# A change to a kernel

A Trainium2 kernel in Tile. Each change is traced through the code before it is run; then its result is given, and at the end why.

## The inputs

From the reference program:

~~~python
D_MODEL = 1024
BATCH = 1
SEQ = 256
DEPTH = 1
GDN_HEADS = 8
GDN_DK = 128
GDN_DV = 128
GDN_CONV = 4
GDN_CHUNK = 64
MLA_HEADS = 8
MLA_Q_RANK = 384
MLA_KV_RANK = 256
MLA_NOPE = 128
MLA_ROPE = 64
MLA_V = 128
ROPE_THETA = 10000.0
Q_BLOCK = 128
D_FF = 2816
FFN_CONV = 3
EPS = 1e-6
SPLIT_SIZES = (
    3 * GDN_HEADS * GDN_DK if GDN_DK == GDN_DV else 2 * GDN_HEADS * GDN_DK + GDN_HEADS * GDN_DV,
    GDN_HEADS * GDN_DV,
    GDN_HEADS,
    GDN_HEADS,
    MLA_Q_RANK,
    MLA_KV_RANK,
    MLA_ROPE,
    D_MODEL,
    D_MODEL,
)
D_IN = sum(SPLIT_SIZES)
SSD_EXPAND = 2
SSD_D_INNER = SSD_EXPAND * D_MODEL
SSD_HEAD_DIM = 64
SSD_N_HEADS = SSD_D_INNER // SSD_HEAD_DIM
SSD_N_GROUPS = 4
SSD_D_STATE = 128
SSD_CONV = 4
SSD_CHUNK = 128
SSD_CONV_DIM = SSD_D_INNER + 2 * SSD_N_GROUPS * SSD_D_STATE
ATT_HEAD_DIM = 64
ATT_N_HEADS = D_MODEL // ATT_HEAD_DIM
ATT_N_KV = 4
ATT_WINDOW = 128
ATT_BLOCK = 128
ATT_SCALE = ATT_HEAD_DIM ** -0.5
ROPE_THETA_2 = 500000.0
def setup_inputs(seed=0):
    out = dict(first_inputs(seed))
    for name, value in second_inputs(seed + 1).items():
        if name != "x":
            out[name + "_2"] = value
    return out
def setup_inputs(seed=0):
    import zlib
    import numpy as np
    out = dict(_drawn_inputs(seed))
    spreads = {}
    factors = {'mla_q_norm_g': 5.277,
     'mla_kv_norm_g': 2.962,
     'conv_b_2': 3.19,
     'ssd_norm_g_2': 3.843,
     'q_norm_g_2': 7.802,
     'k_norm_g_2': 8.0,
     'sinks_2': 52.976,
     'norm2_g_2': 2.867,
     'b_router_group_2': 7.979,
     'b_router_expert_2': 5.308}
    for name, (base, spread) in spreads.items():
        noise = np.random.default_rng([zlib.crc32(name.encode()), seed]).standard_normal(out[name].shape)
        drawn = base * np.exp(spread * noise) if base else spread * noise
        out[name] = __import__('jax').numpy.asarray(drawn.astype(out[name].dtype))
    for name, factor in factors.items():
        out[name] = (out[name] * factor).astype(out[name].dtype)
    return out
~~~

## The kernel

This version passes the check below. Parts that the changes do not touch are left out, as marked.

~~~python
# ... lines 1 to 5 stand in the diff
from concourse import mybir
from concourse._compat import with_exitstack
F = mybir.dt.float32
R = mybir.dt.float32r
I32 = mybir.dt.int32
AF = mybir.ActivationFunctionType
OP = mybir.AluOpType
AX = mybir.AxisListType
PSUM = bass.MemoryType.PSUM
EPS = 1e-6
BIG = -float(2.0 ** 100)
MAGIC = float(0x5F3759DF)
def _consts():
    p = np.arange(128)
    f32 = np.float32
    parts = {}
    parts["ident"] = np.eye(128, dtype=f32)
    parts["tri"] = (p[:, None] <= p[None, :]).astype(f32)
    parts["stri"] = (p[:, None] < p[None, :]).astype(f32)
    parts["ones"] = np.ones((128, 128), f32)
    negt = np.where(p[:, None] > p[None, :], f32(BIG), f32(0)).astype(f32)
    parts["negt"] = negt
    parts["negc"] = negt.T
    parts["negp"] = np.where(p[None, :] <= p[:, None], f32(BIG), f32(0)).astype(f32)
    lev = []
    for s in (1, 2, 4, 8, 16, 32, 64):
        j, i = p[:, None], p[None, :]
        lev.append(((i // (2 * s) == j // (2 * s)) & (i % (2 * s) >= s) & (j % (2 * s) < s)).astype(f32))
    parts["lev"] = np.concatenate(lev, axis=1)
    perm = np.zeros((128, 128), f32)
    perm[(p // 64) * 64 + (p % 64 + 32) % 64, p] = 1.0
    parts["perm"] = perm
    inv = (10000.0 ** (-np.arange(32, dtype=f32) / f32(32))).astype(f32)
    ang = (np.arange(256, dtype=f32)[None, :] * inv[p % 32][:, None]).astype(f32)
    parts["cos"] = np.cos(ang).astype(f32)
    parts["sin"] = (np.sin(ang) * np.where(p % 64 < 32, -1.0, 1.0)[:, None]).astype(f32)
    invf = (500000.0 ** (-np.arange(0, 16, 2, dtype=f32) / f32(16))).astype(f32)
    parts["invf"] = np.tile(invf[None, :], (128, 1))
    parts["iota"] = np.tile(np.arange(32, dtype=f32)[None, :], (128, 1))
    fold = np.zeros((128, 64), f32)
    fold[p, (p // 64) * 32 + p % 32] = 1.0
    parts["fold"] = fold
    parts["iota64"] = np.tile(np.arange(64, dtype=f32)[None, :], (128, 1))
    parts["sel"] = ((p[:, None] % 32 == np.arange(32)[None, :]) & (p[:, None] < 64)).astype(f32)
    parts["desc"] = np.tile((8 - np.arange(8, dtype=f32))[None, :], (128, 1))
    return parts
_C = _consts()
_SETS = {
    "consts": ("ident", "tri", "stri", "ones", "invf", "iota", "fold", "iota64", "sel", "desc"),
    "consts1": ("lev", "perm", "cos", "sin"),
# ... lines 56 to 61 stand in the diff
        self.dbg = dbg or {}
        self.flip = 0
    def pools(self):
        tc, e = self.tc, self.ctx.enter_context
# ... lines 66 to 72 stand in the diff
        c, b = next((c, b) for c, b in ((32, 26), (128, 5), (256, 4)) if w <= c)
        return self.tp.tile([128, c], dt, name=name, tag=f"t{c}", bufs=b)[:, :w]
    def G(self, tag, bufs, name=None, dt=F):
        return self.ph.tile([128, 512], dt, name=name or tag, tag=tag, bufs=bufs)[:, :]
# ... lines 77 to 83 stand in the diff
        self.nc.sync.dma_start(t, self.a[key])
        at = 0
        for k in _SETS[key]:
            w = _C[k].shape[1]
            self.c[k] = t[:, at:at + w]
            at += w
    def dump(self, key, ap, sl=None):
        if key in self.dbg:
            d = self.dbg[key]
            self.nc.sync.dma_start(d if sl is None else sl(d), ap)
    def rsqrt(self, v, n, name="rs"):
        nc = self.nc
        y, t = self.T(n, name), self.T(n, name + "t")
        nc.vector.tensor_scalar(y.bitcast(I32), v.bitcast(I32), -0.5, MAGIC, op0=OP.mult, op1=OP.add)
        for _ in range(3):
            nc.vector.scalar_tensor_tensor(t, y, -0.5, y, op0=OP.mult, op1=OP.mult)
            nc.vector.tensor_tensor(t, t, v, op=OP.mult)
            nc.vector.scalar_tensor_tensor(y, t, 1.5, y, op0=OP.add, op1=OP.mult)
        return y
    def rstd(self, ssq, n, scale, eps=EPS, name="rs"):
        v = self.T(n, name + "v")
        self.nc.vector.tensor_scalar(v, ssq, scale, eps, op0=OP.mult, op1=OP.add)
        return self.rsqrt(v, n, name)
    def softplus(self, x, n):
# ... lines 108 to 110 left out
        nc.scalar.activation(e, m, AF.Exp, scale=-1.0)
        nc.vector.tensor_scalar(s, e, 2.0, None, op0=OP.add)
        nc.vector.reciprocal(s, s)
        nc.vector.tensor_tensor(s, s, e, op=OP.mult)
        nc.vector.tensor_tensor(s2, s, s, op=OP.mult)
        nc.vector.tensor_scalar(p, s2, 1.0 / 15, 1.0 / 13, op0=OP.mult, op1=OP.add)
        for d in (11, 9, 7, 5, 3, 1):
            nc.vector.tensor_tensor(p, p, s2, op=OP.mult)
            nc.vector.tensor_scalar(p, p, 1.0 / d, None, op0=OP.add)
# ... lines 120 to 126 stand in the diff
        raw = raw[:, :n].rearrange("p (a b) -> p a b", a=a)
        self.nc.sync.dma_start(raw, src)
        return raw
    def parts(self, w):
        nc = self.nc
        _, a, b = w.shape
        out = []
        for nm in ("whi", "wlo"):
            t = self.wp.tile([128, 1024], R, name=nm, tag=nm, bufs=self.NHL)
            out.append(t[:, :a * b].rearrange("p (a b) -> p a b", a=a))
        nc.scalar.activation(out[0], w, AF.Copy)
        nc.vector.tensor_tensor(out[1], w, out[0].bitcast(F), op=OP.subtract)
        return out
    def parts4(self, w):
        nc = self.nc
        _, a, b, c = w.shape
        out = []
        for nm in ("whi", "wlo"):
            t = self.wp.tile([128, 1024], R, name=nm, tag=nm, bufs=self.NHL)
            out.append(t[:, :a * b * c].rearrange("p (a b c) -> p a b c", a=a, b=b))
        nc.scalar.activation(out[0], w, AF.Copy)
        nc.vector.tensor_tensor(out[1], w, out[0].bitcast(F), op=OP.subtract)
        return [t.rearrange("p a b c -> p a (b c)") for t in out]
    def split(self, src, hi, lo, scale=None):
        nc = self.nc
        if scale is None:
            nc.scalar.activation(hi, src, AF.Copy)
            nc.vector.tensor_tensor(lo, src, hi.bitcast(F), op=OP.subtract)
        else:
            nc.scalar.activation(hi, src, AF.Copy, scale=scale)
            nc.vector.scalar_tensor_tensor(lo, src, scale, hi.bitcast(F), op0=OP.mult, op1=OP.subtract)
    def mm3(self, out, a, b, first, last):
        mm = self.nc.tensor.matmul
        mm(out, a[0], b[0], start=first, stop=False)
        mm(out, a[0], b[1], start=False, stop=False)
        mm(out, a[1], b[0], start=False, stop=last)
    def feat(self, out, w, x, m=128):
        nk = w[0].shape[1]
        for k in range(nk):
            self.mm3(out, (w[0][:, k, :], w[1][:, k, :]), (x[0][:, k, :], x[1][:, k, :]), k == 0, k == nk - 1)
    def feat2(self, w, x, name="mm"):
        p = self.bank(name)
        for j in range(2):
            self.feat(p[:, j * 256:j * 256 + 256], self.parts(w[:, :, j * 128:j * 128 + 128]), x)
        return p
    def setup(self):
# ... lines 173 to 175 left out
        with self.tc.tile_pool(name="c0", bufs=1) as c0:
# ... lines 177 to 183 left out
        def rows(name, items):
            t = self.T(128, name)
            at, off = 0, {}
# ... lines 187 to 190 left out
            pt = self.bank()
            nc.tensor.transpose(pt[:, :at], t[:at, :], self.c["ident"][:at, :at])
            o = self.cst.tile([128, 128], F, name=name + "T")
# ... lines 194 to 240 left out
    def norm_t(self, x, g, name):
        nc = self.nc
        rs = self.row_rstd(x, name)
        hi, lo = self.U8(name + "hi", R), self.U8(name + "lo", R)
# ... lines 245 to 276 left out
        nc.vector.scalar_tensor_tensor(out if out is not None else y, t, 1.0, y, op0=OP.add, op1=OP.mult)
    def gdn_scalars(self, h):
        nc, a = self.nc, self.a
        w = self.fetch(a["w_in"][0].rearrange("(k p) n -> p k n", p=128)[:, :, 4096:4112], 8, 16)
        p = self.bank("mm")
        self.feat(p[:16, :256], self.parts(w), h)
        ab = self.T(256, "ab")
        nc.vector.tensor_copy(ab[:16, :], p[:16, :256])
        pt = self.bank()
        for t in range(2):
            nc.tensor.transpose(pt[:, t * 16:t * 16 + 16], ab[:16, t * 128:t * 128 + 128], self.c["ident"][:16, :16])
        ptv = pt[:, :32].rearrange("p (t c) -> p t c", t=2)
        x = self.T(16, "dx").rearrange("p (t h) -> p t h", t=2)
        bias = self.b["gdn_dt_bias"][:, None, :].to_broadcast([128, 2, 8])
        nc.vector.tensor_tensor(x, ptv[:, :, 0:8], bias, op=OP.add)
        bt = self.gs.tile([128, 2, 8], F, name="beta")
        nc.scalar.activation(bt, ptv[:, :, 8:16], AF.Tanh, scale=0.5)
        nc.vector.tensor_scalar(bt, bt, 0.5, 0.5, op0=OP.mult, op1=OP.add)
        sp = self.softplus(x.rearrange("p t h -> p (t h)"), 16)
        ea = self.T(8, "ea")
        nc.scalar.activation(ea, self.b["gdn_a_log"], AF.Exp)
        gl = self.gs.tile([128, 2, 8], F, name="glog")
        nc.vector.scalar_tensor_tensor(gl, sp.rearrange("p (t h) -> p t h", t=2), -1.0,
                                       ea[:, None, :].to_broadcast([128, 2, 8]), op0=OP.mult, op1=OP.mult)
        pc = self.bank()
        glf = gl.rearrange("p t h -> p (t h)")
        nc.tensor.matmul(pc[:, 0:16], self.c["tri"], glf, start=True, stop=True)
        nc.tensor.matmul(pc[:, 16:32], self.c["ones"], glf, start=True, stop=True)
        gc = self.gs.tile([128, 2, 8], F, name="gcum")
        ng = self.gs.tile([128, 2, 8], F, name="ngcum")
        eg = self.gs.tile([128, 2, 8], F, name="eg")
        kd = self.gs.tile([128, 2, 8], F, name="kd")
        gcf = gc.rearrange("p t h -> p (t h)")
        nc.vector.tensor_copy(gcf, pc[:, 0:16])
        nc.vector.tensor_scalar(ng, gc, -1.0, None, op0=OP.mult)
        nc.scalar.activation(eg, gc, AF.Exp)
        nc.vector.tensor_tensor(kd.rearrange("p t h -> p (t h)"), pc[:, 16:32], gcf, op=OP.subtract)
        nc.scalar.activation(kd, kd, AF.Exp)
        self.gd = dict(beta=bt, glog=gl, ng=ng, eg=eg, kd=kd)
        self.dump("glog", gl)
        self.dump("beta", bt)
    def gdn_proj(self, h, g):
        nc = self.nc
        win = self.a["w_in"][0].rearrange("(k p) n -> p k n", p=128)
        out = []
        for i in range(4):
            p = self.feat2(self.fetch(win[:, :, i * 1024 + g * 256:i * 1024 + g * 256 + 256], 8, 256), h)
            y = self.G("pr", 8)
            if i < 3:
                n0 = i * 8 + g * 2
                self.conv2(p, y, [[self.v["qkvw"][:, k * 24 + n:k * 24 + n + 1] for k in (3, 2, 1, 0)]
                                  for n in (n0, n0 + 1)])
                self.silu_half(y, 512)
            else:
                t = self.T(512, "th")
                nc.scalar.activation(t, p, AF.Tanh, scale=0.5)
                nc.vector.scalar_tensor_tensor(y, t, 1.0, p, op0=OP.add, op1=OP.mult)
            out.append(y)
        return out
    def gdn_group(self, g, proj):
        nc, c, mm = self.nc, self.c, self.nc.tensor.matmul
        qT, kT, vT, gate = proj
# ... lines 339 to 356 left out
        rs = self.rstd(ssq, 8, 1.0, name="grs")
# ... lines 358 to 426 left out
        for hh in range(2):
# ... lines 428 to 433 left out
        for hh in range(2):
            w, s = ws[:, hh * 256:hh * 256 + 128], ws[:, hh * 256 + 128:hh * 256 + 256]
            u = 2 * hh + 1
            mm(wS[:, hh * 256:hh * 256 + 128], w, s, start=True, stop=True)
            mm(wS[:, hh * 256 + 128:hh * 256 + 256], qT[:, sl(u)], s, start=True, stop=True)
# ... lines 439 to 442 left out
        for hh in range(2):
            nc.scalar.activation(qs[:, hh * 128:hh * 128 + 128], wSv[:, hh, 1, :], AF.Copy,
                                 scale=col(gd["eg"], 2 * hh + 1))
        po = self.bank()
        for u in U:
            mm(po[:, sl(u)], aT[:, sl(u)], uu[:, sl(u)], start=True, stop=True)
        o = self.G("gd", self.NGD, "oo")
        ov = o.rearrange("p (h t d) -> p h t d", h=2, t=2)
        pov = po.rearrange("p (h t d) -> p h t d", h=2, t=2)
        nc.scalar.activation(ov[:, :, 0, :], pov[:, :, 0, :], AF.Copy)
        nc.vector.tensor_tensor(ov[:, :, 1, :], pov[:, :, 1, :], qs.rearrange("p (h d) -> p h d", h=2), op=OP.add)
        sq = self.T(4, "sq")
        nc.vector.tensor_scalar(sq, rs[:, 0:4], 128.0 ** -0.5, None, op0=OP.mult)
        oq = self.T(4, "oq")
        for u in U:
            nc.scalar.activation(junk[:, sl(u)], o[:, sl(u)], AF.Square, scale=sq[:, u:u + 1],
                                 accum_out=oq[:, u:u + 1])
        ro = self.rstd(oq, 4, 1.0 / 128, name="ors")
        nc.vector.tensor_tensor(ro, ro, sq, op=OP.mult)
        on = self.G("gd", self.NGD, "on")
        nc.vector.tensor_tensor(u3(on), u3(o), bc4(ro), op=OP.mult)
# ... lines 464 to 473 stand in the diff
        nc.vector.tensor_reduce(nm[:, 1:2], p[:, 128:384], axis=AX.X, op=OP.max)
        if sink is not None:
            nc.vector.tensor_scalar(nm, nm, scale, sink, op0=OP.mult, op1=OP.max)
# ... lines 477 to 483 stand in the diff
                             accum_out=sm[:, 1:2])
        if sink is not None:
            es = self.T(2, "es")
            nc.scalar.activation(es, nm, AF.Exp, bias=sink)
            nc.vector.tensor_tensor(sm, sm, es, op=OP.add)
# ... lines 489 to 499 stand in the diff
        win = self.a["w_in"][0].rearrange("(k p) n -> p k n", p=128)
        raw = []
        for i in range(3):
            cols = 256 if i < 2 else 192
            w = self.fetch(win[:, :, 4112 + i * 256:4112 + i * 256 + cols], 8, cols)
            y = self.T(512, "lat")
            if i < 2:
                nc.scalar.activation(y, self.feat2(w, h), AF.Copy)
            else:
                p = self.bank("mm")
                self.feat(p[:, 0:256], self.parts(w[:, :, 0:128]), h)
                self.feat(p[0:64, 256:512], self.parts(w[:, :, 128:192]), h)
                nc.scalar.activation(y[:, 0:256], p[:, 0:256], AF.Copy)
                kp = self.T(256, "kp")
                nc.vector.tensor_copy(kp[0:64, :], p[0:64, 256:512])
                nc.vector.tensor_copy(kp[64:128, :], p[0:64, 256:512])
                self.kpe = self.ml.tile([128, 256], F, name="kpe")
                self.rope1(kp, self.kpe)
            raw.append(y)
        at = lambda i: raw[i // 2][:, (i % 2) * 256:(i % 2) * 256 + 256]
        pn = self.bank()
        for i in range(5):
            sq = self.T(256, "lsq")
            nc.scalar.activation(sq, at(i), AF.Square)
            o = pn[:, 0:256] if i < 3 else pn[:, 256:512]
            nc.tensor.matmul(o, c["ones"], sq, start=i in (0, 3), stop=i in (2, 4))
        v = self.T(512, "lv")
# ... lines 527 to 572 stand in the diff
            for k in range(2):
# ... lines 574 to 584 stand in the diff
            mm(ps[:, 0:128], qn[:, q0], kn[:, q0], start=True, stop=False)
            mm(ps[:, 0:128], qpe[r, 0:128], self.kpe[r, 0:128], start=False, stop=False)
            mm(ps[:, 0:128], self.identr, self.negcr, start=False, stop=True)
# ... lines 588 to 604 stand in the diff
        nc.scalar.activation(t, self.feat2(self.fetch(wbr[:, :, c0 + j * 256:c0 + j * 256 + 256], 8, 256), h),
                             AF.Tanh, scale=0.5)
        py = self.bank("mm")
        ws = [self.fetch(w[:, k0:k0 + 8, j * 256:j * 256 + 256], 8, 256) for k0 in range(0, nk, 8)]
        for i in range(2):
            for k0 in range(0, nk, 8):
                wt = self.parts(ws[k0 // 8][:, :, i * 128:i * 128 + 128])
                for k in range(8):
                    K = k0 + k
                    xk = x[0][K // 8][:, K % 8, :], x[1][K // 8][:, K % 8, :]
                    self.mm3(py[:, i * 256:i * 256 + 256], (wt[0][:, k, :], wt[1][:, k, :]), xk, K == 0, K == nk - 1)
        return t, py
    def merge_first(self, h, wbr, first):
        acc = self.U8("acc")
        for j in range(4):
            t, py = self.branch(h, wbr, *first, j)
            self.nc.vector.scalar_tensor_tensor(acc[:, 2 * j:2 * j + 2, :].rearrange("p a b -> p (a b)"), t, 1.0, py,
                                                op0=OP.add, op1=OP.mult)
        return acc
    def merge(self, x, h, wbr, acc, second, wout):
        nc = self.nc
        out = self.accum()
        late = None
        for j in range(4):
            if callable(second):
                t = second(j)
            else:
                t, py = self.branch(h, wbr, *second, j)
                nc.vector.scalar_tensor_tensor(t, t, 1.0, py, op0=OP.add, op1=OP.mult)
            nc.vector.tensor_tensor(t, t, acc[:, 2 * j:2 * j + 2, :].rearrange("p a b -> p (a b)"), op=OP.add)
            m = self.T(512, "mhi", R), self.T(512, "mlo", R)
            self.split(t, *m)
            if late:
                late()
            late = (lambda j, m: lambda: self.accum_mm(out, m, self.fetch(wout[:, 2 * j:2 * j + 2, :], 2, 1024),
                                                       j == 0, j == 3))(j, m)
# ... lines 641 to 647 stand in the diff
            for t in range(2):
                s = slice(k * 256 + t * 128, k * 256 + t * 128 + 128)
                for n in range(2):
                    c = slice(n * 512, n * 512 + 512)
                    self.mm3(out[2 * t + n], (m[0][:, s], m[1][:, s]), (wt[0][:, 0, c], wt[1][:, 0, c]),
                             first and k == 0, last and k == 1)
    def accum_add(self, x, out, scale):
        for i in range(4):
            xv = x[:, i // 2, (i % 2) * 512:(i % 2) * 512 + 512]
            self.nc.vector.scalar_tensor_tensor(xv, out[i], scale, xv, op0=OP.mult, op1=OP.add)
    def block1(self):
        tc, a = self.tc, self.a
# ... lines 660 to 695 stand in the diff
    def ffn(self, x, h):
        nc = self.nc
        w = self.a["w_up"][0].rearrange("(k p) n -> p k n", p=128)
        wd = self.a["w_down"][0].rearrange("(k p) n -> p k n", p=128)
        out = self.accum()
        late = None
        for j in range(11):
            ys = []
            for s in range(2):
                c0 = s * 2816 + j * 256
                p = self.feat2(self.fetch(w[:, :, c0:c0 + 256], 8, 256), h)
# ... lines 707 to 709 left out
                ys.append(y)
            self.silu_half(ys[0], 512)
            nc.gpsimd.tensor_tensor(ys[0], ys[0], ys[1], op=OP.mult)
            m = self.T(512, "mhi", R), self.T(512, "mlo", R)
            self.split(ys[0], *m)
            if late:
                late()
            late = (lambda j, m: lambda: self.accum_mm(out, m, self.fetch(wd[:, 2 * j:2 * j + 2, :], 2, 1024),
                                                       j == 0, j == 10))(j, m)
        late()
        self.accum_add(x, out, 1.0)
# ... lines 721 to 728 left out
    def final_norm(self, x):
        g = self.brow2("norm_final_g")
        rs = self.row_rstd(x, "nf")
# ... lines 732 to 737 left out
    def ssd_scalars(self, h):
# ... lines 739 to 744 left out
        pt = self.bank()
# ... lines 746 to 778 left out
    def ssd_group(self, h, g):
        nc, c, mm, sd = self.nc, self.c, self.nc.tensor.matmul, self.sd
# ... lines 781 to 783 left out
        for i in range(3):
            if i < 2:
                wt = self.fetch(w[:, :, 2048 + g * 512 + i * 256:2048 + g * 512 + i * 256 + 256], 8, 256)
                ns = (4 * g + 2 * i, 4 * g + 2 * i + 1)
            else:
                wt = self.wp.tile([128, 2048], F, name="raw", tag="raw", bufs=self.NRAW)
                wt = wt.rearrange("p (k n) -> p k n", k=8)
                for j in range(2):
                    c0 = 4096 + j * 512 + g * 128
# ... lines 793 to 829 left out
        cb = bc[:, 128:384]
# ... lines 831 to 841 left out
        yb = [self.bank(), self.bank()]
# ... lines 843 to 869 left out
        rs = self.rstd(ssq, 2, 1.0 / 2048, name="zrs")
        nc.vector.tensor_scalar(rs, rs, 0.5, None, op0=OP.mult)
# ... lines 872 to 891 left out
    def ssd_out(self, g, so, acc):
        nc = self.nc
        w = self.a["w_ssd_out_2"][0].rearrange("(k p) n -> p k n", p=128)
        for half in range(2):
            raw = self.fetch(w[:, 4 * g:4 * g + 4, half * 512:half * 512 + 512], 4, 512)
            for j in range(2):
                wt = self.parts(raw[:, :, j * 256:j * 256 + 256])
# ... lines 899 to 910 left out
    def tokmm(self, x, w, nk, n0, n, kstep, evac):
        banks = [self.bank("mm") for _ in range(2)]
        for k0 in range(0, nk, kstep):
            kk = min(kstep, nk - k0)
            raw = self.fetch(w[:, k0:k0 + kk, n0:n0 + n], kk, n)
            for k1 in range(0, kk, 2):
                wt = self.parts(raw[:, k1:k1 + 2, :])
# ... lines 918 to 954 left out
    def head_norm(self, p, nh, g, out, t):
# ... lines 956 to 962 left out
        rs = self.rstd(ssq, nh, 1.0 / 64, name="hrs")
# ... lines 964 to 975 left out
    def swa_kv(self, h):
        nc = self.nc
        self.vv = self.gs.tile([128, 2, 256], F, name="vv2")
# ... lines 979 to 996 left out
    def swa_q(self, h, n):
# ... lines 998 to 1005 left out
        for j in range(2):
# ... lines 1007 to 1013 left out
            out.append(o)
        return out
    def swa_pair(self, qT, hp):
        nc, mm = self.nc, self.nc.tensor.matmul
        g = hp // 2
        po = self.bank()
        for i in range(2):
            r = slice(i * 64, i * 64 + 64)
            ps = self.bank()
            mm(ps[:, 0:128], qT[r, 0:128], self.kT[r, g, 0:128], start=True, stop=False)
            mm(ps[:, 0:128], self.identr, self.negcr, start=False, stop=True)
            mm(ps[:, 128:384], qT[r, 128:256], self.kT[r, g, 0:256], start=True, stop=False)
            mm(ps[:, 128:256], self.identr, self.negpr, start=False, stop=False)
            mm(ps[:, 256:384], self.identr, self.negcr, start=False, stop=True)
            hd = 2 * hp + i
            eT = self.attend(ps, 64.0 ** -0.5, self.b["sinks_2"][:, hd:hd + 1])
            mm(po[0:64, i * 256:i * 256 + 256], self.vv[:, 0, g * 64:g * 64 + 64], eT[:, 0:256], start=True, stop=False)
            mm(po[0:64, i * 256 + 128:i * 256 + 256], self.vv[:, 1, g * 64:g * 64 + 64], eT[:, 256:384],
               start=False, stop=True)
        for i in range(2):
            r = slice(i * 64, i * 64 + 64)
            self.split(po[0:64, i * 256:i * 256 + 256], self.ao[0][r, hp, :], self.ao[1][r, hp, :])
        if "swa" in self.dbg:
            o = self.T(256, "dbw")
            for i in range(2):
                nc.vector.tensor_copy(o[i * 64:i * 64 + 64, :], po[0:64, i * 256:i * 256 + 256])
            self.dump("swa", o, lambda d: d[:, hp * 256:hp * 256 + 256])
    def block2(self, x):
# ... lines 1042 to 1049 stand in the diff
            self.gs = es.enter_context(tc.tile_pool(name="gs2", bufs=1))
            self.rope2()
            self.ssd_scalars(h)
            self.swa_kv(h)
            self.ao = self.U8("aohi", R), self.U8("aolo", R)
            ys = self.U8("yssd")
            late = None
            for g in range(4):
# ... lines 1058 to 1060 left out
                if late:
                    self.ssd_out(*late)
                late = (g, so, ys)
# ... lines 1064 to 1066 left out
            self.ssd_out(*late)
            acc = self.merge_first(h, self.win2(), (7712, wt("w_attn_out_2"), ([self.ao[0]], [self.ao[1]]), 8))
            def second(j):
                c0 = 6688 + j * 256
                t = self.T(512, "mt")
                nc.scalar.activation(t, self.feat2(self.fetch(self.win2()[:, :, c0:c0 + 256], 8, 256), h),
                                     AF.Tanh, scale=0.5)
# ... lines 1074 to 1076 left out
            self.merge(x, h, None, acc, second, wt("w_out_2"))
            self.dump("x4", x)
    def h2_parts(self, x):
        nc = self.nc
        g = self.brow2("norm2_g_2")
        rs = self.row_rstd(x, "n4")
        v = lambda t: t.rearrange("p (t a) b -> p t (a b)", t=2)
        hi, lo = v(self.U8("h2hi", R)), v(self.U8("h2lo", R))
# ... lines 1085 to 1117 left out
    def route(self, hT):
        nc, c, mm = self.nc, self.c, self.nc.tensor.matmul
# ... lines 1120 to 1163 left out
        A = self.T(128, "rA")
# ... lines 1165 to 1188 left out
        nc, mm = self.nc, self.nc.tensor.matmul
# ... lines 1190 to 1217 left out
        raw = self.ph.tile([128, 2048], F, name="raw2", tag="raw2", bufs=self.NRAW2)
        raw = raw.rearrange("p (a b) -> p a b", a=a)
        self.nc.sync.dma_start(raw, src)
        return raw
    def moe(self, x, h2):
        nc, a, c, mm = self.nc, self.a, self.c, self.nc.tensor.matmul
# ... lines 1224 to 1228 left out
        gathered, zs, py = {}, {}, {}
        ring = [0]
        def up(n):
            zz = self.T(512, "zz")
            for i in range(2):
                e = 2 * n + i
                pz = self.bank("mm")
                for k0 in range(0, 8, 4):
                    if k0 == 0:
                        raw = self.wp.tile([128, 2048], F, name="raw", tag="raw", bufs=self.NRAW)
                    else:
                        raw = self.ph.tile([128, 2048], F, name="raw2", tag="raw2", bufs=self.NRAW2)
                    raw = raw.rearrange("p (k s n) -> p k s n", k=4, s=2)
                    nc.sync.dma_start(raw[:, :, 0, :], wg[e][:, k0:k0 + 4, :])
                    nc.sync.dma_start(raw[:, :, 1, :], wu[e][:, k0:k0 + 4, :])
                    rv = raw.rearrange("p k s n -> p k (s n)")
                    for k1 in range(0, 4, 2):
                        wt = self.parts(rv[:, k1:k1 + 2, :])
# ... lines 1247 to 1253 left out
        def down(n):
# ... lines 1255 to 1266 left out
            for i in range(2):
                j = 2 * pr + i
                hi, lo = pads[:, j, 0], pads[:, j, 1]
                o = slice(j * 32, j * 32 + 32)
                self.split(hv[:, :, i * 32:i * 32 + 32], hi[:, :, o], lo[:, :, o])
                raw = (self.fetch if i else self.fetch2)(wd[2 * n + i], 2, 1024)
                for k in range(2):
                    wt = self.parts(raw[:, k:k + 1, :])
# ... lines 1275 to 1305 left out
    def overflow(self, x, h2):
        nc, a, c, mm = self.nc, self.a, self.c, self.nc.tensor.matmul
# ... lines 1308 to 1315 left out
        with tc.For_i(0, n) as _:
            nc.vector.tensor_scalar(base, base, 32.0, None, op0=OP.add)
            nc.vector.memset(ecnt, 0.0)
            with tc.For_i(0, 64) as e:
                raw = [self.wp.tile([128, 2048], F, name="raw", tag="raw", bufs=self.NRAW) for _ in range(3)]
# ... lines 1321 to 1350 left out
                for s in range(2):
                    for k in range(8):
                        mm(pz[:32, s * 256:s * 256 + 256], xT[:, k * 32:k * 32 + 32],
                           raw[s][:, k * 256:k * 256 + 256], start=k == 0, stop=k == 7)
                th = self.T(256, "xth")
                nc.scalar.activation(th[:32, :], pz[:32, 0:256], AF.Tanh, scale=0.5)
# ... lines 1357 to 1363 left out
                ps = self.bank()
                for t in range(2):
                    nc.tensor.transpose(ps[:32, t * 128:t * 128 + 128], SW[:, t * 32:t * 32 + 32], c["ident"])
                SWT = self.T(256, "xST")
                nc.vector.tensor_copy(SWT[:32, :], ps[:32, :256])
                for m in range(2):
                    py = self.bank()
                    for k in range(2):
                        mm(py[:32, :], hT[:, k * 32:k * 32 + 32],
                           raw[2][:, k * 1024 + m * 512:k * 1024 + m * 512 + 512], start=k == 0, stop=k == 1)
                    y = self.T(512, "xy")
                    nc.vector.tensor_copy(y[:32, :], py[:32, :])
                    for t in range(2):
                        po = self.bank()
                        mm(po, SWT[:32, t * 128:t * 128 + 128], y[:32, :], start=True, stop=True)
                        xv = x[:, t, m * 512:m * 512 + 512]
                        nc.vector.tensor_tensor(xv, xv, po, op=OP.add)
    def block3(self, x):
# ... lines 1382 to 1389 stand in the diff
            self.moe(x, h2)
            self.overflow(x, h2)
            self.nc.sync.dma_start(self.a["out"][0].rearrange("(t p) d -> p t d", p=128), x)
_NAMES = (
    "x", "norm_mix_g", "w_in", "conv_qkv_w", "gdn_a_log", "gdn_dt_bias", "gdn_norm_g", "mla_q_norm_g", "w_uq",
    "mla_kv_norm_g", "w_ukv", "w_o_gdn", "w_o_mla", "w_out", "norm_ffn_g", "w_up", "conv_ffn_w", "w_down",
# ... lines 1396 to 1401 left out
def tile_two_blocks(ctx: ExitStack, tc: tile.TileContext, aps):
# ... lines 1403 to 1408 left out
def kernel(**inputs):
    import concourse.bacc as bacc
    from concourse.bass_utils import run_bass_kernel_spmd
# ... lines 1412 to 1421 left out
~~~

## The check

Each version is built for the chip and then run in the instruction-level simulator with its race detector on. The run must end, and the outputs must be finite and agree with the reference within bounds. A version can fail by a data race, a semaphore race, a deadlock, NaN or inf, wrong values, a read of memory that it has not written, or a refusal by the build. The simulator fills memory that was never written with NaN and refuses most reads of bytes that still belong to an earlier tile. Tile gives a tile its slot at its first write; tiles of one tag take their slots in the order in which the code first writes them, while other ready work may be reordered; a deadlock over slots is found when the kernel is built.

## Change 1, to the kernel above

~~~diff
--- before.py
+++ after.py
@@ -1,5 +1,5 @@
 import math
-from contextlib import ExitStack
+from contextlib import ExitStack, contextmanager
 import numpy as np
 import concourse.bass as bass
 import concourse.tile as tile
@@ -56,6 +56,9 @@
     "consts0": ("negt", "negc", "negp"),
 }
 _CARR = {s: np.ascontiguousarray(np.concatenate([_C[k] for k in ks], axis=1)) for s, ks in _SETS.items()}
+PLAN1 = "G0 P1 L0 M0 A0 M1 A1 P2 ob0 G1 M2 A2 ob1 M3 A3 oa0 P3 G2 ob2 gb0 gb1 gb2 gb3 ob3 oa1 G3 cb0 ga0 ga1 ga2 ga3 oa2 oa3"
+def pair(t, j):
+    return t[:, 2 * j:2 * j + 2, :].rearrange("p a b -> p (a b)")
 class Kern:
     def __init__(self, ctx, tc, aps, dbg=None):
         self.ctx, self.tc, self.nc, self.a = ctx, tc, tc.nc, aps
@@ -66,7 +69,21 @@
         self.cst = e(tc.tile_pool(name="cst", bufs=1))
         self.tp = e(tc.tile_pool(name="tp", bufs=1))
         self.wp = e(tc.tile_pool(name="wp", bufs=1))
-        self.ps = e(tc.tile_pool(name="ps", bufs=1, space=PSUM))
+    def phase(self, es, name, n512, banks):
+        e, tc = es.enter_context, self.tc
+        self.ph = e(tc.tile_pool(name=name, bufs=1))
+        self.ps = e(tc.tile_pool(name=name + "ps", bufs=1, space=PSUM))
+        self.n512, self.banks = n512, banks
+    def streams(self, *names):
+        at = self.tc.cur_priority
+        self.rank = {n: at + 20000 * i for i, n in enumerate(names)}
+        self.tc.cur_priority = at + 20000 * len(names)
+    @contextmanager
+    def on(self, name):
+        tc = self.tc
+        keep, tc.cur_priority = tc.cur_priority, self.rank[name]
+        yield
+        self.rank[name], tc.cur_priority = tc.cur_priority, keep
     def T(self, w, name, dt=F):
         if w > 256:
             return self.ph.tile([128, 512], dt, name=name, tag="t512", bufs=self.n512)[:, :w]
@@ -77,7 +94,7 @@
     def U8(self, name, dt=F):
         return self.tp.tile([128, 8, 256], dt, name=name, tag="u8", bufs=7)
     def bank(self, name="sm"):
-        return self.ps.tile([128, 512], F, name=name, tag=name, bufs={"mm": 3, "sm": 5}[name])
+        return self.ps.tile([128, 512], F, name=name, tag=name, bufs=self.banks[name])
     def consts(self, key, pool):
         n = _CARR[key].shape[1]
         t = pool.tile([128, n], F, name=key)
@@ -120,7 +137,7 @@
         nc.vector.scalar_tensor_tensor(p, p, 2.0, s, op0=OP.mult, op1=OP.mult)
         nc.vector.scalar_tensor_tensor(p, x, 0.0, p, op0=OP.max, op1=OP.add)
         return p
-    NRAW, NHL = 5, 3
+    NRAW, NHL = 4, 3
     def fetch(self, src, a, b):
         n = a * b
         raw = self.wp.tile([128, 2048], F, name="raw", tag="raw", bufs=self.NRAW)
@@ -464,10 +481,11 @@
         pt = turned(on)
         of = self.G("gd", self.NGD, "of")
         nc.vector.scalar_tensor_tensor(of, pt, self.v["gdn"], gate, op0=OP.mult, op1=OP.mult)
-        f = lambda t: t[:, 2 * g:2 * g + 2, :].rearrange("p h t -> p (h t)")
-        self.split(of, f(self.oa[0]), f(self.oa[1]))
+        out = self.T(512, "ofhi", R), self.T(512, "oflo", R)
+        self.split(of, *out)
         self.dump("o_a", of, lambda d: d[:, g * 512:g * 512 + 512])
-    def attend(self, p, scale, sink=None):
+        return out
+    def attend(self, p, scale, sink=None, bank="sm"):
         nc = self.nc
         nm = self.T(2, "nm")
         nc.vector.tensor_reduce(nm[:, 0:1], p[:, 0:128], axis=AX.X, op=OP.max)
@@ -477,7 +495,7 @@
             nc.vector.tensor_scalar(nm, nm, -1.0, None, op0=OP.mult)
         else:
             nc.vector.tensor_scalar(nm, nm, -scale, None, op0=OP.mult)
-        e = self.T(512, "pe")
+        e = self.ph.tile([128, 384], F, name="pe", tag="pe", bufs=3)
         sm = self.T(2, "sm")
         nc.scalar.activation(e[:, 0:128], p[:, 0:128], AF.Exp, scale=scale, bias=nm[:, 0:1], accum_out=sm[:, 0:1])
         nc.scalar.activation(e[:, 128:384], p[:, 128:384], AF.Exp, scale=scale, bias=nm[:, 1:2],
@@ -489,11 +507,11 @@
         nc.vector.reciprocal(sm, sm)
         nc.vector.tensor_scalar(e[:, 0:128], e[:, 0:128], sm[:, 0:1], None, op0=OP.mult)
         nc.vector.tensor_scalar(e[:, 128:384], e[:, 128:384], sm[:, 1:2], None, op0=OP.mult)
-        pt = self.bank()
+        pt = self.bank(bank)
         for i in range(3):
             nc.tensor.transpose(pt[:, i * 128:i * 128 + 128], e[:, i * 128:i * 128 + 128], self.c["ident"])
-        eT = self.T(512, "pT")
-        nc.scalar.activation(eT[:, :384], pt[:, :384], AF.Copy)
+        eT = self.ph.tile([128, 384], F, name="pT", tag="pe", bufs=3)
+        nc.scalar.activation(eT, pt[:, :384], AF.Copy)
         return eT
     def mla_latent(self, h):
         nc, c = self.nc, self.c
@@ -527,46 +545,48 @@
         nc.vector.tensor_scalar(v[:, 0:256], pn[:, 0:256], 1.0 / 384, EPS, op0=OP.mult, op1=OP.add)
         nc.vector.tensor_scalar(v[:, 256:512], pn[:, 256:512], 1.0 / 256, EPS, op0=OP.mult, op1=OP.add)
         rs = self.rsqrt(v, 512, "lrs")
-        hi = self.ml.tile([128, 5, 256], R, name="lathi")
-        lo = self.ml.tile([128, 5, 256], R, name="latlo")
+        a8 = self.U8("lata", R)
+        b2 = self.ml.tile([128, 2, 256], R, name="latb")
+        hi = [a8[:, i, :] for i in range(5)]
+        lo = [a8[:, 5 + i, :] for i in range(3)] + [b2[:, i, :] for i in range(2)]
         for i in range(5):
             g = self.v["gq"][:, i:i + 1] if i < 3 else self.v["gkv"][:, i - 3:i - 2]
             r = rs[:, 0:256] if i < 3 else rs[:, 256:512]
             nc.vector.scalar_tensor_tensor(at(i), at(i), g, r, op0=OP.mult, op1=OP.mult)
-            self.split(at(i), hi[:, i, :], lo[:, i, :])
-        self.lat = (hi, lo)
-    def rope1(self, x, out):
-        nc = self.nc
-        p = self.bank()
+            self.split(at(i), hi[i], lo[i])
+        self.latq = a8[:, 0:3, :], a8[:, 5:8, :]
+        self.latkv = a8[:, 3:5, :], b2
+    def rope1(self, x, out, bank="sm"):
+        nc = self.nc
+        p = self.bank(bank)
         nc.tensor.matmul(p[:, :256], self.c["perm"], x, start=True, stop=True)
         t = self.T(256, "rp")
         nc.vector.tensor_tensor(t, p[:, :256], self.c["sin"], op=OP.mult)
         nc.vector.tensor_tensor(out, x, self.c["cos"], op=OP.mult)
         nc.vector.tensor_tensor(out, out, t, op=OP.add)
-    def mla_pair(self, g, wkv):
-        nc, mm = self.nc, self.nc.tensor.matmul
-        hi, lo = self.lat
+    def mla_proj(self, g):
+        nc = self.nc
+        xq, xkv = self.latq, self.latkv
+        tile = lambda n, w: self.ph.tile([128, 512], F, name=n, tag="aq", bufs=self.NAQ)[:, :w]
         wuq = self.a["w_uq"][0].rearrange("(k p) n -> p k n", p=128)
         rv = self.fetch(wuq[:, :, g * 384:g * 384 + 384], 3, 384).rearrange("p k (h c) -> p k h c", h=2)
-        xq = (hi[:, 0:3, :], lo[:, 0:3, :])
-        xkv = (hi[:, 3:5, :], lo[:, 3:5, :])
         p = self.bank("mm")
         for j in range(2):
             self.feat(p[:, j * 256:j * 256 + 256], self.parts(rv[:, :, j, 0:128]), xq)
-        qn = self.T(512, "qn")
+        qn = tile("qn", 512)
         nc.scalar.activation(qn, p, AF.Copy)
         p = self.bank("mm")
-        wpe = self.parts4(rv[:, :, :, 128:192])
-        self.feat(p[:, 0:256], wpe, xq)
+        self.feat(p[:, 0:256], self.parts4(rv[:, :, :, 128:192]), xq)
         qp = self.T(256, "qp")
         nc.scalar.activation(qp, p[:, 0:256], AF.Copy)
         qpe = self.T(256, "qpe")
-        self.rope1(qp, qpe)
-        wkv = self.parts(wkv)
+        self.rope1(qp, qpe, "mm")
+        w = self.a["w_ukv"][0].rearrange("(k p) n -> p k n", p=128)
+        wkv = self.parts(self.fetch(w[:, :, g * 512:g * 512 + 512], 2, 512))
         p = self.bank("mm")
         for j in range(2):
             self.feat(p[:, j * 256:j * 256 + 256], [x[:, :, j * 256:j * 256 + 128] for x in wkv], xkv)
-        kn = self.T(512, "kn")
+        kn = tile("kn", 512)
         nc.scalar.activation(kn, p, AF.Copy)
         p = self.bank("mm")
         for t in range(2):
@@ -574,11 +594,14 @@
                 wv = [x[:, k, :].rearrange("p (h s c) -> p h s c", h=2, s=2)[:, :, 1, :] for x in wkv]
                 xs = [x[:, k, t * 128:t * 128 + 128] for x in xkv]
                 self.mm3(p[:, t * 256:t * 256 + 256], xs, wv, k == 0, k == 1)
-        vv = self.T(512, "vv")
+        vv = tile("vv", 512)
         nc.scalar.activation(vv, p, AF.Copy)
-        po = self.bank()
+        return qn, qpe, kn, vv
+    def mla_attn(self, g, qn, qpe, kn, vv):
+        nc, mm = self.nc, self.nc.tensor.matmul
+        out = [self.ph.tile([128, 512], R, name=n, tag="ob", bufs=2) for n in ("obhi", "oblo")]
         for hh in range(2):
-            ps = self.bank()
+            ps = self.bank("at")
             q0, q1 = slice(hh * 256, hh * 256 + 128), slice(hh * 256 + 128, hh * 256 + 256)
             ka = slice(hh * 256, hh * 256 + 256)
             r = slice(hh * 64, hh * 64 + 64)
@@ -588,17 +611,53 @@
             mm(ps[:, 128:384], qn[:, q1], kn[:, ka], start=True, stop=False)
             mm(ps[:, 128:384], qpe[r, 128:256], self.kpe[r, 0:256], start=False, stop=False)
             mm(ps[:, 256:384], self.identr, self.negcr, start=False, stop=True)
-            eT = self.attend(ps, 192.0 ** -0.5)
-            o = po[:, hh * 256:hh * 256 + 256]
-            mm(o, vv[:, hh * 128:hh * 128 + 128], eT[:, 0:256], start=True, stop=False)
-            mm(po[:, hh * 256 + 128:hh * 256 + 256], vv[:, 256 + hh * 128:256 + hh * 128 + 128], eT[:, 256:384],
-               start=False, stop=True)
-        f = lambda t: t[:, 2 * g:2 * g + 2, :].rearrange("p h t -> p (h t)")
-        self.split(po, f(self.ob[0]), f(self.ob[1]))
-        if "o_b" in self.dbg:
-            o = self.T(512, "dbo")
-            nc.vector.tensor_copy(o, po)
-            self.dump("o_b", o, lambda d: d[:, g * 512:g * 512 + 512])
+            eT = self.attend(ps, 192.0 ** -0.5, bank="at")
+            po = self.bank("at")
+            mm(po[:, 0:256], vv[:, hh * 128:hh * 128 + 128], eT[:, 0:256], start=True, stop=False)
+            mm(po[:, 128:256], vv[:, 256 + hh * 128:256 + hh * 128 + 128], eT[:, 256:384], start=False, stop=True)
+            self.split(po[:, 0:256], out[0][:, ka], out[1][:, ka])
+            if "o_b" in self.dbg:
+                o = self.T(256, "dbo")
+                nc.vector.tensor_copy(o, po[:, 0:256])
+                self.dump("o_b", o, lambda d: d[:, g * 512 + hh * 256:g * 512 + hh * 256 + 256])
+        return out
+    def gate(self, h, wbr, c0, dst, js=range(4)):
+        for j in js:
+            p = self.feat2(self.fetch(wbr[:, :, c0 + j * 256:c0 + j * 256 + 256], 8, 256), h)
+            self.nc.scalar.activation(pair(dst, j), p, AF.Tanh, scale=0.5)
+    def out_part(self, w, g, o, acc):
+        raw = self.fetch(w[:, 2 * g:2 * g + 2, :], 2, 1024)
+        for j in range(4):
+            if j % 2 == 0:
+                wt = self.parts(raw[:, :, j * 256:j * 256 + 512])
+            p = self.bank("mm")
+            for i in range(2):
+                c = slice((j % 2) * 256 + i * 128, (j % 2) * 256 + i * 128 + 128)
+                for k in range(2):
+                    s = slice(k * 256, k * 256 + 256)
+                    self.mm3(p[:, i * 256:i * 256 + 256], (wt[0][:, k, c], wt[1][:, k, c]), (o[0][:, s], o[1][:, s]),
+                             k == 0, k == 1)
+            if g == 0:
+                self.nc.scalar.activation(pair(acc, j), p, AF.Copy)
+            else:
+                self.nc.vector.tensor_tensor(pair(acc, j), pair(acc, j), p, op=OP.add)
+    def gated(self, t, y, j, add=None):
+        nc = self.nc
+        nc.vector.scalar_tensor_tensor(pair(y, j), pair(t, j), 1.0, pair(y, j), op0=OP.add, op1=OP.mult)
+        if add is not None:
+            nc.vector.tensor_tensor(pair(y, j), pair(y, j), pair(add, j), op=OP.add)
+    def mix_out(self, x, y, w):
+        out = self.accum()
+        late = None
+        for j in range(4):
+            m = self.T(512, "mhi", R), self.T(512, "mlo", R)
+            self.split(y(j), *m)
+            if late:
+                late()
+            late = (lambda j, m: lambda: self.accum_mm(out, m, self.fetch(w[:, 2 * j:2 * j + 2, :], 2, 1024),
+                                                       j == 0, j == 3))(j, m)
+        late()
+        self.accum_add(x, out, 0.5)
     def branch(self, h, wbr, c0, w, x, nk, j):
         nc = self.nc
         t = self.T(512, "mt")
@@ -641,7 +700,7 @@
         late()
         self.accum_add(x, out, 0.5)
     def accum(self):
-        return [self.bank() for _ in range(4)]
+        return [self.bank(n) for n in (("at", "at", "sm", "sm") if "at" in self.banks else ("sm",) * 4)]
     def accum_mm(self, out, m, w, first, last):
         for k in range(2):
             wt = self.parts(w[:, k:k + 1, :])
@@ -660,36 +719,62 @@
         wt = lambda n: a[n][0].rearrange("(k p) n -> p k n", p=128)
         with ExitStack() as es:
             e = es.enter_context
-            self.ph = e(tc.tile_pool(name="ph1", bufs=1))
-            self.n512, self.NGD = 7, 9
+            self.phase(es, "ph1", 5, {"mm": 3, "sm": 3, "at": 2})
+            self.NGD, self.NAQ = 9, 5
             x = self.load_x4()
             self.setup()
             self.gs = e(tc.tile_pool(name="gs", bufs=1))
             self.ml = e(tc.tile_pool(name="ml", bufs=1))
             self.consts("consts1", self.ml)
             h = self.norm_t(x, self.v["g1"], "n1")
-            self.oa = self.U8("oahi", R), self.U8("oalo", R)
-            self.gdn_scalars(h)
-            proj = self.gdn_proj(h, 0)
-            self.mla_latent(h)
-            self.ob = self.U8("obhi", R), self.U8("oblo", R)
-            for g in range(4):
-                self.gdn_group(g, proj)
-                if g < 3:
-                    proj = self.gdn_proj(h, g + 1)
-                if g % 2 == 0:
-                    wkv2 = self.fetch(wt("w_ukv")[:, :, g * 512:g * 512 + 1024], 2, 1024)
-                self.mla_pair(g, wkv2[:, :, (g % 2) * 512:(g % 2) * 512 + 512])
-            one = lambda p: ([p[0]], [p[1]])
-            acc = self.merge_first(h, wt("w_in"), (5840, wt("w_o_mla"), one(self.ob), 8))
+            self.streams("chain", "attn", "fill")
+            ya, yb, ta, tb = None, None, None, None
+            proj, mla, oa, ob = {}, {}, {}, {}
+            win, woa, wob = wt("w_in"), wt("w_o_gdn"), wt("w_o_mla")
+            with self.on("chain"):
+                self.gdn_scalars(h)
+                proj[0] = self.gdn_proj(h, 0)
+            for step in PLAN1.split():
+                op, g = step[:-1], int(step[-1])
+                if op == "G":
+                    with self.on("chain"):
+                        oa[g] = self.gdn_group(g, proj.pop(g))
+                elif op == "A":
+                    with self.on("attn"):
+                        ob[g] = self.mla_attn(g, *mla.pop(g))
+                else:
+                    with self.on("fill"):
+                        if op == "P":
+                            proj[g] = self.gdn_proj(h, g)
+                        elif op == "L":
+                            self.mla_latent(h)
+                        elif op == "M":
+                            mla[g] = self.mla_proj(g)
+                        elif op == "oa":
+                            ya = ya or self.U8("ya")
+                            self.out_part(woa, g, oa.pop(g), ya)
+                        elif op == "ob":
+                            yb = yb or self.U8("yb")
+                            self.out_part(wob, g, ob.pop(g), yb)
+                        elif op == "ga":
+                            ta = ta or self.U8("ta")
+                            self.gate(h, win, 4816, ta, [g])
+                        elif op == "gb":
+                            tb = tb or self.U8("tb")
+                            self.gate(h, win, 5840, tb, [g])
+                        elif op == "cb":
+                            for j in range(4):
+                                self.gated(tb, yb, j)
             x = self.load_x()
-            self.merge(x, h, wt("w_in"), acc, (4816, wt("w_o_gdn"), one(self.oa), 8), wt("w_out"))
+            def y(j):
+                self.gated(ta, ya, j, yb)
+                return pair(ya, j)
+            self.mix_out(x, y, wt("w_out"))
             self.dump("x1", x)
         return x
     def block1b(self, x):
         with ExitStack() as es:
-            self.ph = es.enter_context(self.tc.tile_pool(name="ph2", bufs=1))
-            self.n512 = 14
+            self.phase(es, "ph2", 14, {"mm": 3, "sm": 5})
             h = self.norm_t(x, self.v["gf"], "n2")
             self.ffn(x, h)
             self.dump("x2", x)
@@ -1042,8 +1127,7 @@
         tc, a, nc = self.tc, self.a, self.nc
         wt = lambda n: a[n][0].rearrange("(k p) n -> p k n", p=128)
         with ExitStack() as es:
-            self.ph = es.enter_context(tc.tile_pool(name="ph3", bufs=1))
-            self.n512 = 24
+            self.phase(es, "ph3", 24, {"mm": 3, "sm": 5})
             self.final_norm(x)
             self.dump("x3", x)
             h = self.norm_t(x, self.v["g3"], "n3")
@@ -1382,8 +1466,8 @@
         tc = self.tc
         with ExitStack() as es:
             self.gs = es.enter_context(tc.tile_pool(name="gs3", bufs=1))
-            self.ph = es.enter_context(tc.tile_pool(name="ph4", bufs=1))
-            self.n512, self.NRAW2 = 13, 4
+            self.phase(es, "ph4", 13, {"mm": 3, "sm": 5})
+            self.NRAW2 = 4
             self.router_weights()
             h2, hT = self.h2_parts(x)
             self.route(hT)
~~~

### Trace

1. Hunks in order.
   - `contextmanager` import.
   - `PLAN1` and `pair`.
   - The shared PSUM pool goes. `phase` opens an SBUF pool and a PSUM pool per block, and `streams`/`on` move `tc.cur_priority`.
   - `bank` reads `self.banks`.
   - `NRAW` goes 5 to 4.
   - `gdn_group` returns two `T(512)` tiles (tag `t512`) instead of writing `oa` (tag `u8`).
   - `attend` uses a new tag `pe` with 3 slots, and takes a bank name.
   - `mla_latent` packs its result in one `u8` tile plus `latb`.
   - `mla_pair` splits into `mla_proj` (tag `aq`, 5 slots) and `mla_attn` (tag `ob`, 2 slots; banks `at`).
   - New `gate`, `out_part`, `gated`, `mix_out`; `accum` takes two `at` and two `sm` banks.
   - `block1` sets `n512` to 5 (was 7) and runs the plan. The other blocks keep 14, 24 and 13.

2. PSUM: `{"mm": 3, "sm": 3, "at": 2}` makes 8 banks, and `{"mm": 3, "sm": 5}` makes 8. The Trainium skill's PSUM page gives 8 banks of 2 KiB per partition, so each phase fits. `self.phase` in `block1` precedes `self.setup()`, which calls `bank()`, so `self.ps` exists. `accum` in block 1 asks for exactly 2 `at` and 2 `sm`.

3. SBUF in block 1, bytes per partition. Added: `aq` 5 x 2048 = 10240, `ob` 2 x 2048 = 4096, `pe` 3 x 1536 = 4608, `latb` 2048; together 20992. Removed: `lathi` and `latlo` 10240, two `t512` slots 4096, one `raw` slot 8192; together 22528. The net is -1536, so this phase shrinks. Phase 3 gains 4608 for `pe` and loses 8192 for `raw`.

4. Latent packing: `hi` is `a8[:, 0..4]`, `lo` is `a8[:, 5..7]` then `b2[:, 0..1]`. `latq` = `a8[:, 0:3]`, `a8[:, 5:8]`, the hi and lo of 0 to 2. `latkv` = `a8[:, 3:5]`, `b2`, the hi and lo of 3 and 4. Indices agree, and every slice is written by `split(at(i), hi[i], lo[i])`.

5. Tag `u8`, 7 slots: h hi, h lo, `lata`, `yb`, `tb`, `ya`, `ta` is 7 in total. Any `u8` use in the unprinted parts of `load_x4` or `load_x` cannot be judged here.

6. Tag `pr`, 8 slots, 4 per projection. P0 and P1 fill it. P2 comes after G0, which reads projection 0, and P3 comes after G1. No projection waits for a later group.

7. Tag `aq`, 5 slots. M0 takes 3. M1's `vv` needs M0's `qn` released, and A0 releases it, earlier in the plan. M2 follows A1, M3 follows A2. Closed by the order `M0 A0 M1 A1`.

8. Tag `ob`, 2 slots. A0 fills both; A1 writes `out[0]` before `ob0` in code order, and `ob0` is what frees A0's pair. Does `ob0` depend on A1? A1 head 0 stalls at `self.split(po[:, 0:256], ...)`, holding one `at` bank; head 1 can get `ps` and its `nm` and `sm`, then stalls for `pt`. P2 and `ob0` use `raw`, `whi`, `wlo`, `mm`, `pr`, `u8` and perhaps temporaries, none of which A1 has still to write first in the printed lines. `ob0` can run ahead of the stalled stream, so this does not form a cycle by itself.

9. Tag `t512`, 5 slots. Every `T(w)` with `w > 256` lands here: `return self.ph.tile([128, 512], dt, name=name, tag="t512", bufs=self.n512)`. G0 now makes `ofhi` and `oflo`. Their reader is `oa0`, placed after A3, so they remain held through L0.

10. Run L0 by hand. `y = self.T(512, "lat")` three times, i = 0, 1, 2. Are these released early? `at(i)` is `raw[i // 2]`, so i = 0 to 4 covers all three, and each is read in the final loop by `nc.vector.scalar_tensor_tensor(at(i), at(i), g, r, ...)`, where `r` comes from `rs`. All three therefore live until `rs` is complete. With G0's pair the count is 2 + 3 = 5 held slots.

11. Next first write: `v = self.T(512, "lv")`, by `nc.vector.tensor_scalar(v[:, 0:256], pn[:, 0:256], ...)`. It needs a sixth slot. The lats cannot be freed before `rs`, and `rs` needs `v`. G0's pair is freed only by `oa0`.

12. Could `oa0` be pulled ahead in the `fill` stream? It writes `raw` and `whi`/`wlo` tiles, and those of M0 come earlier in the code under the same tags, so M0's must be written first. M0's `self.parts(...)` tiles are read by `feat` with `xq`, which is `latq`, which L0 produces. With `NHL` 3, M0's first three pairs of `whi`/`wlo` fill the tag and stay held until L0 ends, so `oa0` cannot obtain weights.

13. Does the finding depend on G0's pair? Drop it: three lats, then `lv`, then `self.rsqrt(v, 512, "lrs")`, whose line is `y, t = self.T(n, name), self.T(n, name + "t")`. `v` is read in every round by `nc.vector.tensor_tensor(t, t, v, op=OP.mult)`, and `y` persists as the result. Live together: 3 + 1 + 2 = 6, against 5. L0 alone overfills the tag. The former `n512` of 7 left one slot over.

14. Remaining places. G1 to G3 would hold further `of` pairs in `t512`: after G1 and before `oa0` four of five slots are held, leaving one for projection temporaries such as `y`/`th`. That adds pressure but comes later. `out_part` slices: `wt` covers 512 columns and `c` reaches (1)*256 + 128 + 128 = 512, in bounds. In `cb0`, `gated` reads `tb` and `yb` after they are written: `cb0` follows `gb0..3` and `ob3`.

15. Weighing. PSUM, SBUF totals, latent indices and tags `aq`, `pr`, `ob` hold. The `t512` tag needs six simultaneous tiles inside `mla_latent` and has five, on every schedule, whatever the priorities. The write to `lrst` or, with G0's pair held, to `lv` waits for a release that depends on that same write. The forecast is a slot deadlock found when the kernel is built, before any value or race could be seen.

Verdict before the run: it deadlocks (chance of passing: 4 in 100).

### Result

The version deadlocked.

~~~text
DeadlockException: Deadlock detected!
Tile whi_1450 (needed by I-1452, InstActivation from kernel.py::154) is waiting for a slot of tag 'whi' (without tag= or offset=, a tile's tag is its name) of pool 'wp' (bufs=3); all of that tag's slots are held by whi_1397, whi_1410, whi_1426.
Tile sm_2081 (needed by I-2082, InstMatmult from kernel.py::364) is waiting for a slot of tag 'sm' (without tag= or offset=, a tile's tag is its name) of pool 'ph1ps' (bufs=3); all of that tag's slots are held by sm_1346, sm_2037, sm_2048.
Tile raw_1765 (needed by I-1766, InstDMACopy from kernel.py::145) is waiting for a slot of tag 'raw' (without tag= or offset=, a tile's tag is its name) of pool 'wp' (bufs=4); all of that tag's slots are held by raw_1448, raw_1544, raw_1598, raw_1694.
Tile lv_1362 (needed by I-1363, InstTensorScalarPtr from kernel.py::545) is waiting for a slot of tag 't512' of pool 'ph1' (bufs=5); all of that tag's slots are held by lat_1155, lat_1216, lat_1277, ofhi_873, oflo_874.
If the tiles on a line above must be live at the same time, raise bufs= for their tag or give some of them another tag.
  line 1503, in kernel: with tile.TileContext(nc) as tc:
~~~

## Trying a fix

Steps 11 and 13 found it: the t512 line shows lv_1362 waiting behind lat_1155, lat_1216, lat_1277, ofhi_873 and oflo_874. L0 needs four slots elsewhere. Tag aq has five, unused before M0, so lat and lv can go there without more SBUF.

~~~diff
--- before.py
+++ after.py
@@ -521,5 +521,5 @@
             cols = 256 if i < 2 else 192
             w = self.fetch(win[:, :, 4112 + i * 256:4112 + i * 256 + cols], 8, cols)
-            y = self.T(512, "lat")
+            y = self.ph.tile([128, 512], F, name="lat", tag="aq", bufs=self.NAQ)[:, :]
             if i < 2:
                 nc.scalar.activation(y, self.feat2(w, h), AF.Copy)
@@ -542,5 +542,5 @@
             o = pn[:, 0:256] if i < 3 else pn[:, 256:512]
             nc.tensor.matmul(o, c["ones"], sq, start=i in (0, 3), stop=i in (2, 4))
-        v = self.T(512, "lv")
+        v = self.ph.tile([128, 512], F, name="lv", tag="aq", bufs=self.NAQ)[:, :]
         nc.vector.tensor_scalar(v[:, 0:256], pn[:, 0:256], 1.0 / 384, EPS, op0=OP.mult, op1=OP.add)
         nc.vector.tensor_scalar(v[:, 256:512], pn[:, 256:512], 1.0 / 256, EPS, op0=OP.mult, op1=OP.add)
~~~

L0 then takes four of five aq slots, all released before M0 needs its third one, and t512 holds ofhi, oflo, lrs and lrst, four of five. No slot is added. Later, two pairs of ofhi and oflo leave one t512 slot, which oa0 and oa1 relieve in time. The risk is left-out temporaries in the gdn code, or the ob tag, where A1 and A3 stall until ob0 and ob2 run ahead of them. Chance of passing: 77 in 100.

The patched version passed the check.

The run confirms that L0's four tiles fit in `aq` and that the plan completes with `ob` at 2 slots; the patched version was not run on a chip. The patch cures the fault, and the printed lines show no overlap lost: `kn` needs L0 anyway. "L0 needs four slots elsewhere" is false: 8 tiles against 5 means three. A2 also waits, for `ob1`. Of the two risks named, the gdn temporaries were a guess at left-out lines; the `ob` waits stand in the printed plan.

## Why change 1 failed

The deciding rule is that a tile takes its slot at its first write and keeps it until its last use: L0 alone has six `t512` tiles live at once, and the tag had five slots. That tiles of one tag are first written in code order also kept `oa0` from running ahead to free G0's pair. The slot at first write and the order within a tag are the stated behaviour of the builder; the message shows a wait at a first write, not the order within a tag. Before the change, `oa` lived in `u8` and `t512` had 7 slots, which held L0's 6 tiles.

On a chip. The build stops while the instructions are being ordered, so no program exists and nothing reaches a chip.

The trace in hindsight. The forecast was right. Steps 9 to 11 decided it; step 12 also foresaw the full `whi` tag. Step 13's count of 6 is correct, and so is the one slot left over at 7.

Step 14 is false in "projection temporaries such as `y`/`th`": in `gdn_proj`, `y = self.G("pr", 8)` is in tag `pr`, and only `th` is a printed `t512` tile there. Step 8 is false in that head 1 "then stalls for `pt`": the two `Exp` activations are the last readers of its `ps`, so that `at` bank is free for `pt` and then for `po`, and head 1 goes on to its own `split`. The conclusion of step 8 stands. The pressure worry of step 14, like the `ob` ordering in step 8, is settled by the patched version, which keeps the plan, 5 `t512` slots and 2 `ob` slots. Step 5 left open what `load_x4` and `load_x` take from `u8`; their lines are left out, and the patched version completes with 7 slots.

To carry over. When a change lowers a tag's slot count, or gives that tag more tiles or tiles that live longer, add the tiles still to be read at each later first write, including those inside helpers such as `rsqrt`, and compare with `bufs`.
